# A change to a kernel

A Trainium2 kernel in Tile for eight cores. Each change is traced through the code before it is run; then its result is given, and at the end why.

## The inputs

From the reference program:

~~~python
D_MODEL = 1024
BATCH = 1
SEQ = 256
DEPTH = 2
CHUNK = 64
HEAD_DIM = 64
EPS = 1e-6
ATTN_HEADS = 8
ATTN_WIDTH = ATTN_HEADS * HEAD_DIM
LEFT_CHUNKS = 8
BAND_CHUNKS = LEFT_CHUNKS + 1
BAND_LEN = BAND_CHUNKS * CHUNK
MAX_REL = 128
REL_TABLE = MAX_REL + CHUNK
SSM_WIDTH = D_MODEL // 4
SSM_GROUP = 16
SSM_GROUPS = SSM_WIDTH // SSM_GROUP
SSM_STATE = 64
DT_MIN = 1e-3
DT_MAX = 1e-1
RET_HEADS = 4
RET_WIDTH = RET_HEADS * HEAD_DIM
ROPE_BASE = 10000.0
MIX_WIDTH = ATTN_WIDTH + SSM_WIDTH + RET_WIDTH
IN_WIDTH = 3 * ATTN_WIDTH + SSM_WIDTH + 4 * RET_WIDTH
N_GROUPS = 4
EXPERTS_PER_GROUP = 8
N_EXPERTS = N_GROUPS * EXPERTS_PER_GROUP
TOP_K = 2
EXPERT_FF = 256
kernel_name = "hybrid_streaming_encoder_hmoe"
~~~

The reference program's inputs, by name, type and shape, before any split over the cores:

~~~text
x: bfloat16 [1, 256, 1024]
c: bfloat16 [1, 1024]
norm1_g: bfloat16 [2, 1024]
norm2_g: bfloat16 [2, 1024]
w_ada: bfloat16 [2, 1024, 6144]
b_ada: bfloat16 [2, 6144]
w_in: bfloat16 [2, 1024, 2816]
attn_rel_bias: bfloat16 [2, 8, 192]
ssm_a_re: bfloat16 [2, 16, 64]
ssm_a_im: bfloat16 [2, 16, 64]
ssm_log_dt: bfloat16 [2, 16]
ssm_b_re: bfloat16 [2, 16, 64, 16]
ssm_b_im: bfloat16 [2, 16, 64, 16]
ssm_c_re: bfloat16 [2, 16, 16, 64]
ssm_c_im: bfloat16 [2, 16, 16, 64]
ssm_d: bfloat16 [2, 256]
ssm_w_glu: bfloat16 [2, 256, 256]
ssm_b_glu: bfloat16 [2, 256]
ret_gn_g: bfloat16 [2, 256]
w_out: bfloat16 [2, 1024, 1024]
moe_w_group: bfloat16 [2, 1024, 4]
moe_b_group: bfloat16 [2, 4]
moe_w_expert: bfloat16 [2, 1024, 32]
moe_b_expert: bfloat16 [2, 32]
moe_w_gate: bfloat16 [2, 32, 1024, 256]
moe_w_up: bfloat16 [2, 32, 1024, 256]
moe_w_down: bfloat16 [2, 32, 256, 1024]
final_g: bfloat16 [1024]
~~~

## The kernel

This version passes the check below. Parts that the changes do not touch are left out, as marked.

~~~python
import math
import numpy as np
import ml_dtypes
import concourse.bass as bass
from concourse import mybir
BF = mybir.dt.bfloat16
F32 = mybir.dt.float32
I32 = mybir.dt.int32
E = mybir.EngineType
A = mybir.ActivationFunctionType
O = mybir.AluOpType
X = mybir.AxisListType.X
RG = [list(range(8))]
CORES = ("core_a", "core_b", "hbm")
EPS = 1e-6
MAGIC = 12582912.0
C1 = 6.28125
C2 = 2.0 * math.pi - C1
TWO_PI = 6.2831845
CAP = 64
def input_shard_spec():
    return {
# ... lines 23 to 51 left out
    lg = np.log1p(-np.exp2(-5.0 - np.arange(4)))
# ... lines 53 to 60 left out
def kernel(tc, ins, outs):
# ... lines 62 to 66 left out
    scr = nc.dram_tensor("rb_scratch", [2, 512], BF)
    pid = nc.sync.partition_id()
    V, S, G, PE, SP = nc.vector, nc.scalar, nc.gpsimd, nc.tensor, nc.sync
    sync = mybir.DependencyInfo(mybir.DependencyClass.Sync, mybir.DependencyReason.DATA)
    def tt(o, a, b, op, e=None):
        return (e or V).tensor_tensor(out=o, in0=a, in1=b, op=op)
    def ts(o, a, s1, op0, s2=None, op1=None, e=None):
        kw = {} if op1 is None else dict(op1=op1)
        return (e or V).tensor_scalar(out=o, in0=a, scalar1=s1, scalar2=s2, op0=op0, **kw)
    def stt(o, a, s, b, op0, op1):
        return V.scalar_tensor_tensor(out=o, in0=a, scalar=s, in1=b, op0=op0, op1=op1)
    with (
# ... lines 79 to 82 left out
    ):
        def ps(dt=F32, name="ps"):
            return pm.tile([128, 512 if dt == F32 else 1024], dt, name=name, tag="ps")
        modp = [kp.tile([128, 8, n], F32, name=f"modp{i}") for i, n in enumerate((16, 32, 16, 32))]
        yts = [kp.tile([128, 2, 32], BF, name=f"yts{l}") for l in range(2)]
        h2k = [[kp.tile([128, 2, 512], BF, name=f"h2k{l}{j}") for j in range(2)] for l in range(2)]
        msk = [kp.tile([128, 2, 4], BF, name=f"msk{l}") for l in range(2)]
        cwk = [kp.tile([128, 2, 4], BF, name=f"cwk{l}") for l in range(2)]
        mrv = [[kp.tile([128, 8, 64], BF, name=f"mrv{l}{j}") for j in range(4)] for l in range(2)]
        prv = [[kp.tile([128, 8, 64], BF, name=f"prv{l}{j}") for j in range(4)] for l in range(2)]
        hT1 = [[kp.tile([128, 4, 256], BF, name=f"hT1_{l}{j}") for j in range(2)] for l in range(2)]
        fin = [kp.tile([128, 2, 256], BF, name=f"fin{j}") for j in range(4)]
        wrt = kp.tile([128, 8, 2, 36], BF, name="wrt")
        shared = [wrt[:]] + [t[:] for t in modp + yts + sum(prv, []) + sum(h2k, []) + msk + cwk + sum(mrv, []) + hT1[0] + hT1[1] + fin]
        with tc.collective(replica_groups=RG, shared_outs=shared, sems=len(shared)) as cc:
            nsem = [0]
            def xchg(dst, src, **kw):
                sem = cc.sems[nsem[0]]
                nsem[0] += 1
                inc = cc.remote_dma_broadcast_einops(dst, src, remote_sem=sem, **kw)
                cc.wait_inc(sem, inc, acquire=[dst])
            paced = []
            WINDOW = 6
            def pload(o, i):
                d = SP.dma_start(out=o, in_=i)
                if len(paced) >= WINDOW:
                    tc.add_manual_dep(d.ins, paced[-WINDOW].ins.name, sync, reason="pace")
                paced.append(d)
                return d
            ccol = kp.tile([128, 1], BF, name="ccol")
            SP.dma_start(out=ccol[:], in_=ins["c"][:, :].rearrange("o p -> p o"))
            wada = kp.tile([128, 6144], BF, name="wada", tag="wada")
            SP.dma_start(out=wada[:, 0:2048], in_=ins["w_ada"][0, :, 0:2048])
            xown = kp.tile([32, 1024], BF, name="xown")
            cst = kp.tile([128, 768], BF, name="cst")
            SP.dma_start(out=cst[:, 0:256], in_=cst_d[:, 0:256])
            SP.dma_start(out=xown[:], in_=ins["x"][0, bass.ds(pid * 32, 32), :])
            rb = kp.tile([2, 192], BF, name="rb")
            bgl = kp.tile([1, 2, 256], BF, name="bgl")
            are = kp.tile([128, 2], BF, name="are")
            aim = kp.tile([128, 2], BF, name="aim")
            ldt = kp.tile([128, 2], BF, name="ldt")
# ... lines 125 to 129 left out
            dmy = kp.tile([128, 4], F32, name="dmy")
            epst = kp.tile([128, 1], F32, name="epst")
            V.memset(dmy[:], 0.0)
            econ = kp.tile([128, 2], F32, name="econ")
            G.memset(econ[:], math.e)
            V.memset(epst[:], EPS)
            nhalf = kp.tile([128, 2], F32, name="nhalf")
            V.memset(nhalf[:], -0.5)
            onesrow = kp.tile([1, 32], BF, name="onesrow")
            V.memset(onesrow[:], 1.0)
            bbs = [kp.tile([128, 2, 128], BF, name=f"bb{l}") for l in range(2)]
            for l in range(2):
                V.memset(bbs[l][:], 0.0)
            cb = kp.tile([32, 2, 2, 128], BF, name="cb")
# ... lines 144 to 146 left out
            perm = kp.tile([128, 128], BF, name="perm")[:]
            anti = kp.tile([128, 128], BF, name="anti")[:]
            masked = kp.tile([1, 128], BF, name="masked")
            V.memset(masked[:], 0.0)
            V.memset(masked[:, 0:64], -30000.0)
            row64 = kp.tile([1, 64], BF, name="row64")
            V.memset(row64[:], 1.0)
            trow = kp.tile([128, 256], BF, name="trow")[:]
            slot = kp.tile([128, 4 * CAP], BF, name="slot")[:]
            full = kp.tile([128, 128], BF, name="full")[:]
            tri = kp.tile([128, 128], BF, name="tri")[:]
            G.iota(trow, pattern=[[1, 256]], base=0, channel_multiplier=0, allow_small_or_imprecise_dtypes=True)
            win = [kp.tile([128, 8, 448], BF, name="win", tag="win")]
# ... lines 160 to 176 left out
            rowsA = kp.tile([96, 128], BF, name="rowsA")
            SP.dma_start(out=rowsA[:], in_=ins["b_ada"][:, :].rearrange("l (j p) -> (l j) p", p=128))
            rowsB = kp.tile([40, 128], BF, name="rowsB")
# ... lines 180 to 183 left out
            rbx = kp.tile([2, 512], BF, name="rbx")
            hk = [kp.tile([128, 384], BF, name=f"hk{l}") for l in range(2)]
            br = kp.tile([128, 2, 2, 16], BF, name="br")
            dd = kp.tile([32, 2], BF, name="dd")
            dec = kp.tile([128, 384], BF, name="dec")
            wrs = kp.tile([128, 2, 36], BF, name="wrs")
            gng = kp.tile([128, 2, 32], BF, name="gng")
            gnh = kp.tile([128, 2, 32], F32, name="gnh")
            mod = kp.tile([128, 96], F32, name="mod")
            bada = kp.tile([128, 96], F32, name="bada")
            gvec = kp.tile([128, 40], F32, name="gvec")
            scal = kp.tile([128, 4, 8], F32, name="scal")
            cond = kp.tile([128, 1], BF, name="cond")
            small = lambda nm: kp.tile([128, 2], F32, name=nm)
            mark = {}
            fills = []
            def fill():
                if fills:
                    next(fills[0], None)
            def mod_send(i, w, c0, n, split=None, e=None):
                p = ps(name="pmod")
                def mm(a, b):
                    for j in range(a, b):
                        PE.matmul(p[:, j:j + 1], lhsT=w[:, (c0 % 48 + j) * 128:(c0 % 48 + j + 1) * 128],
                                  rhs=cond[:], start=True, stop=True)
                mm(0, split or n)
                m = kp.tile([128, n], F32, name=f"mods{i}")
                def go():
                    if split:
                        mm(split, n)
                    last = S.copy(out=m[:], in_=p[:, 0:n]) if e is S else V.tensor_copy(m[:], p[:, 0:n])
                    xchg(modp[i][:], m[:], repeat="R p f -> S p R f")
                    return last
                return go
            def mod_recv(i, c0, n):
                V.tensor_reduce(out=mod[:, c0:c0 + n], in_=modp[i][:].rearrange("p r j -> p j r"), axis=X, op=O.add)
                fill()
                tt(mod[:, c0:c0 + n], mod[:, c0:c0 + n], bada[:, c0:c0 + n], O.add)
                fill()
            def make_scale(l, which):
                sc = mod[:, l * 48 + which * 24 + 8: l * 48 + which * 24 + 16]
                stt(scal[:, l * 2 + which, :], sc, 1.0, gvec[:, which * 16 + l * 8: which * 16 + l * 8 + 8], O.add, O.mult)
                fill()
                return scal[:, l * 2 + which, :], mod[:, l * 48 + which * 24: l * 48 + which * 24 + 8]
            def warm(n):
                pw = ps(name="pw")
                for i in range(n):
                    PE.matmul(pw[:, 0:256], lhsT=ident, rhs=cst[:, 0:256], start=(i == 0), stop=(i == n - 1))
            def norm(xT, scale_shift, outs_bf, nwarm=0, r_first=False, reload=A.Exp, pre=None):
                sq = wk.tile([128, 8, 32], BF, name="nsq")
# ... lines 234 to 242 left out
                m = wk.tile([128, 32], F32, name="nms")
                S.activation(out=m[:], in_=p[:, 0:32], func=A.Sqrt, bias=epst[:])
                xs = wk.tile([128, 8, 32], F32, name="nxs")
                r = wk.tile([128, 32], F32, name="nrs")
# ... lines 247 to 264 left out
                xr = [wk.tile([128, 4, 32], F32, name=f"nxr{j}") for j in range(2)]
# ... lines 266 to 276 left out
            def send_h1(l, xT, reload=A.Exp, pre=None):
                def ss():
                    if l == 0:
                        mod_recv(0, 0, 16)
                    else:
                        return sc1
                    return make_scale(l, 0)
                h1b = [kp.tile([128, 4, 32], BF, name=f"h1b{l}{j}") for j in range(2)]
                last = norm(xT, ss, [t[:] for t in h1b], nwarm=(24 if l == 0 else 10), r_first=(l == 0), reload=reload, pre=pre)
                for j in range(2):
                    xchg(hT1[l][j][:], h1b[j][:], repeat="R p k t -> S p k (R t)")
                return last
            cosT, ssA, ssB = [], [], []
            def ssm_tables(l, inter=iter(())):
                for _ in ssm_tables2(l, inter):
                    pass
                return tabfin[0]
            tabfin = []
            def ssm_tables2(l, inter=iter(())):
                c2 = kp.tile([128, 512], BF, name=f"cosT{l}")
                s2 = kp.tile([128, 512], BF, name=f"sinA{l}")
                s3 = kp.tile([128, 512], BF, name=f"sinB{l}")
                jobs = [(c2[:, 0:256], 0.25), (s2[:, 0:256], 0.0)]
                fs = [wk.tile([128, 256], F32, name=f"scf256{i}", tag=f"scf256{i}") for i in range(2)]
                ks = [wk.tile([128, 256], F32, name=f"sck256{i}", tag=f"sck256{i}") for i in range(2)]
# ... lines 302 to 315 left out
                def fin():
                    G.tensor_copy(c2[:, 256:512], c2[:, 0:256])
                    ts(s2[:, 256:512], s2[:, 0:256], -1.0, O.mult, e=G)
                    G.tensor_copy(s3[:, 0:256], s2[:, 0:256])
                    G.tensor_copy(s3[:, 256:512], s2[:, 0:256])
                tabfin.append(fin)
            def ssm_weights(l):
                bb = bbs[l]
                t1 = wk.tile([128, 2, 16], F32, name="bt1")
                t2 = wk.tile([128, 2, 16], F32, name="bt2")
                ts(t1[:], br[:, l], wr[:, l:l + 1], O.mult)
                ts(t2[:], br[:, l], wi[:, l:l + 1], O.mult)
                for g in range(2):
                    q = slice(g * 64, (g + 1) * 64)
                    o = bb[q].rearrange("p j (c f) -> p j c f", c=4)[:, :, :, g * 16:(g + 1) * 16]
                    four = lambda x: x.unsqueeze(1).to_broadcast([64, 4, 16])
                    tt(o[:, 0], four(t1[q, 0, :]), four(t2[q, 1, :]), O.subtract)
                    tt(o[:, 1], four(t1[q, 1, :]), four(t2[q, 0, :]), O.add)
            def ssm_weights_t(l):
                bb = bbs[l]
                p = ps(BF)
                bT = kp.tile([128, 256], BF, name=f"bT{l}")
# ... lines 338 to 341 left out
                cT = kp.tile([128, 3, 32], BF, name=f"cT{l}")
# ... lines 343 to 348 left out
            def ssm_skip(l):
                p = ps()
                PE.matmul(p[:, 0:32], lhsT=rep4[:], rhs=dgo[l][:], start=True, stop=True)
                dg = kp.tile([128, 32], BF, name=f"dg{l}")
                return dg, lambda: V.tensor_copy(dg[:], p[:, 0:32])
            def attn_bias(l):
                p = ps()
                PE.matmul(p[:, 0:256], lhsT=anti, rhs=hk[l][:, 128:384], start=True, stop=False)
                PE.matmul(p[:, 256:512], lhsT=anti, rhs=hk[l][:, 0:256], start=False, stop=False)
                for c in (64, 448):
                    PE.matmul(p[:, c:c + 64], lhsT=masked[:], rhs=row64[:], start=False, stop=(c == 448))
                b = kp.tile([128, 512], BF, name=f"bias{l}")
                if l == 0:
                    S.copy(out=b[:], in_=p[:])
                else:
                    V.tensor_copy(b[:], p[:])
                return b
            S.activation(out=dmy[0:1, 0:1], in_=dmy[0:1, 1:2], func=A.Tanh)
            th = kp.tile([128, 1], F32, name="cth")
            S.activation(out=th[:], in_=ccol[:], func=A.Tanh, scale=0.5)
            cf = kp.tile([128, 1], F32, name="cf")
# ... lines 370 to 381 left out
            def behind(x):
                def ld(o, i):
                    d = SP.dma_start(out=o, in_=i)
                    tc.add_manual_dep(d.ins, x.ins.name, sync, reason="behind the exchange")
                return ld
            load_win(0, behind(last), range(2, 5))
            SP.dma_start(out=wada[:, 2048:3072], in_=ins["w_ada"][0, :, 2048:3072])
            xT = kp.tile([128, 8, 32], F32, name="xT0")
# ... lines 390 to 393 left out
            def rows_in():
                pT = ps(BF)
                PE.transpose(pT[:, 0:96], rowsA[:], ident[0:96, 0:96])
                PE.transpose(pT[:, 96:136], rowsB[:], ident[0:40, 0:40])
                mark["pT"] = pT
# ... lines 399 to 441 left out
            def load_rbb():
                G.dma_start(out=rbb[:, :, 0:4], in_=ins["moe_b_group"][:, :].unsqueeze(0))
                G.dma_start(out=rbb[:, :, 4:36], in_=ins["moe_b_expert"][:, :].unsqueeze(0))
# ... lines 445 to 480 left out
            rbb = kp.tile([1, 2, 36], BF, name="rbb")
            def load_wada(l, c0, n, after=None):
                for c in range(c0, c0 + n, 1024):
                    d = pload(wada[:, c:c + 1024], ins["w_ada"][l, :, c:c + 1024])
                    if after is not None:
                        tc.add_manual_dep(d.ins, after.ins.name, sync, reason="behind the exchange")
            def load_mid(l, hook=None):
                wr = kp.tile([96, 1024], BF, name="wor", tag="wor")
                wo = kp.tile([128, 2, 1024], BF, name="wo", tag="wo")
                wg = kp.tile([128, 2, 256], BF, name="wglu", tag="wglu")
                pload(wr[0:64, :], ins["w_out"][l, bass.ds(pid * 64, 64), :])
                pload(wr[64:96, :], ins["w_out"][l, bass.ds(pid * 32 + 768, 32), :])
                if hook is not None:
                    hook()
                pload(wg[:], ins["ssm_w_glu"][l].rearrange("(q h) f -> q h f", h=2))
                for h in range(2):
                    pload(wo[:, h, :], ins["w_out"][l, 512:768].rearrange("(q h) f -> q h f", h=2)[:, h, :])
                return wr, wo, wg
            mguA = kp.tile([128, 4, 8, 2, 256], BF, name="mgu")
            mdA = kp.tile([128, 4, 2, 1024], BF, name="md")
# ... lines 501 to 518 left out
            rep4 = kp.tile([32, 128], BF, name="rep4")
            dgo = [kp.tile([32, 32], BF, name=f"dgo{l}") for l in range(2)]
            def pool_tables(part):
                if part == 1:
                    G.affine_select(out=tri, in_=full, pattern=[[1, 128]], compare_op=O.is_ge, fill=0.0, base=0, channel_multiplier=-1)
                    G.iota(slot, pattern=[[0, 4], [1, CAP]], base=1, channel_multiplier=0, allow_small_or_imprecise_dtypes=True)
                    return
                G.tensor_copy(rep4[:].rearrange("p (c m) -> p c m", c=4), ident[0:32, 0:32].unsqueeze(1).to_broadcast([32, 4, 32]))
                for l in range(2):
                    ts(dgo[l][:], ident[0:32, 0:32], dd[:, l:l + 1], O.mult, e=G)
# ... lines 529 to 532 left out
            def mixers(l, hT, w, send):
                def rhs(k):
                    return hT[k // 4][:, k % 4, :]
# ... lines 536 to 538 left out
                def proj(p_, n, c, k0):
                    for k in range(k0, k0 + 4):
                        PE.matmul(p_[0:n, 0:256], lhsT=w[:, k, c:c + n], rhs=rhs(k), start=(k == 0), stop=(k == 7))
                proj(prq, 128, 128, 0)
                def proj_u(k0):
                    for k in range(k0, k0 + 4):
                        PE.matmul(pu[(k % 4) * 32:(k % 4 + 1) * 32, 0:256], lhsT=w[:, k, 416:448], rhs=rhs(k),
                                  start=(k < 4), stop=(k >= 4))
                proj_u(0)
                proj(prq, 128, 128, 4)
                rq = wk.tile([128, 256], BF, name="rq")
# ... lines 550 to 554 left out
                u_ = wk.tile([128, 256], BF, name="u_")
# ... lines 556 to 565 left out
                r0 = wk.tile([128, 256], BF, name="r0")
                r1 = wk.tile([128, 256], BF, name="r1")
                tt(r0[:], rq[:], ct, O.mult)
                tt(r1[:], psw[:, 0:256], st, O.mult)
                q_ = wk.tile([64, 256], BF, name="q_")
                k_ = wk.tile([64, 256], BF, name="k_")
                b_ = wk.tile([128, 512], BF, name="b_", tag="b_")
# ... lines 573 to 578 left out
                qr = wk.tile([64, 256], BF, name="qr")
                kr = wk.tile([64, 256], BF, name="kr")
# ... lines 581 to 583 left out
                z0 = wk.tile([128, 512], BF, name="z0", tag="z0")
                z1 = wk.tile([128, 512], BF, name="z1", tag="z1")
                z = wk.tile([128, 512], BF, name="z", tag="z")
                x0 = wk.tile([128, 512], BF, name="x0", tag="x0")
                x1 = wk.tile([128, 512], BF, name="x1", tag="x1")
# ... lines 589 to 593 left out
                def token_major(i):
                    for k in range(8):
                        PE.matmul(ptm[:, i * 256:i * 256 + 160], lhsT=rhs(k)[:, i * 128:(i + 1) * 128],
                                  rhs=w[:, k, 256:416], start=(k == 0), stop=(k == 7))
# ... lines 598 to 606 left out
                innf = wk.tile([128, 384], F32, name="innf")
# ... lines 608 to 620 left out
                def scan(j):
                    c = slice(j * 256, (j + 1) * 256)
                    V.tensor_tensor_scan(out=z[:, c], data0=rr[:, l:l + 1].to_broadcast([128, 256]),
                                         data1=pz[:, c], initial=0.0, op0=O.mult, op1=O.add)
                inn = wk.tile([128, 384], BF, name="inn")
                tt(inn[:], innf[:], dec[:], O.mult, e=G)
                mx = wk.tile([128, 2], F32, name="mx")
                V.reduce_max(out=mx[:, 0:1], in_=pssc[:, 0:128], axis=X, negate=True)
                V.reduce_max(out=mx[:, 1:2], in_=pssc[:, 256:512], axis=X, negate=True)
                P_ = wk.tile([128, 384], BF, name="P_")
                sm = wk.tile([128, 2], F32, name="sm")
# ... lines 632 to 634 left out
                dgs = wk.tile([128, 2, 128], BF, name="dgs")
                V.reciprocal(out=sm[:], in_=sm[:])
                scan(1)
                vv = wk.tile([128, 2, 160], BF, name="vv")
                S.copy(out=vv[:], in_=ptm3[:, :, 0:160])
                gt = wk.tile([128, 2, 32], F32, name="gt")
# ... lines 641 to 645 left out
                gg = wk.tile([128, 2, 32], F32, name="gg")
# ... lines 647 to 651 left out
                mv = wk.tile([128, 2, 2], F32, name="mv")
                st6 = [wk.tile([128, 6], F32, name=f"st6{i}") for i in range(2)]
                vr = wk.tile([128, 2], F32, name="vr")
                rs = wk.tile([128, 2], F32, name="rs")
# ... lines 656 to 670 left out
                PT = wk.tile([128, 384], BF, name="PT")
# ... lines 672 to 678 left out
                yr = wk.tile([128, 2, 32], F32, name="yr")
                for i in range(2):
                    stt(yr[:, i, :], pyr[:, i * 64:i * 64 + 32], mv[:, i, 0:1], gt[:, i, :], O.subtract, O.mult)
                yg = wk.tile([128, 2, 32], BF, name="yg")
# ... lines 683 to 692 left out
                ycat = wk.tile([96, 256], BF, name="ycat")
# ... lines 694 to 699 left out
                py = ps(name="py")
# ... lines 701 to 705 left out
                ysT = wk.tile([32, 256], BF, name="ysT")
# ... lines 707 to 709 left out
            yb = kp.tile([128, 8, 32], BF, name="yb")
            for l in range(2):
                def send(src):
                    xchg(yts[l][:], src[:], rearrange="R (p h) (S t) -> S (R p) h t", sizes=dict(p=16, t=32, h=2))
                ycat = mixers(l, hT1[l], win[l], send)
                wor, wo, wglu = mid
                for j in range(4):
# ... lines 717 to 721 left out
                    psrc = wk.tile([128, 2, 8, 32], BF, name="psrc", tag=f"psrc{j}")
                    mark["ys"] = (V.tensor_copy if j % 2 == 0 else S.copy)(out=psrc[:].rearrange("p k s t -> p (k s t)"), in_=pa[:])
                    xchg(prv[l][j][:].rearrange("p r (k t) -> p r k t", k=2), psrc[:], rearrange="R p k S t -> S p R k t")
                for c in chunks[16:28]:
                    d = pload(*c)
                    tc.add_manual_dep(d.ins, mark["ys"].ins.name, sync, reason="behind the exchange")
                shh = wk.tile([128, 8], BF, name="shh")
                shl = wk.tile([128, 8], BF, name="shl")
                s_, sh_ = scal[:, l * 2 + 1, :], mod[:, l * 48 + 24: l * 48 + 32]
                def mod_mid():
                    mod_recv(1 + 2 * l, 16 + 48 * l, 32)
                    make_scale(l, 1)
                    V.tensor_copy(shh[:], sh_)
                    tt(shl[:], sh_, shh[:], O.subtract)
# ... lines 736 to 741 left out
                ysh = wk.tile([128, 2, 32], F32, name="ysh")
# ... lines 743 to 747 left out
                def psum_in(j, r0=0):
                    for r in range(r0, 8):
                        PE.matmul(po[j // 2][:, (j % 2) * 64:(j % 2 + 1) * 64], lhsT=ident, rhs=prv[l][j][:, r, :],
                                  start=(j % 2 == 0 and r == 0), stop=(j == 3 and r == 7))
                sg = wk.tile([128, 64], F32, name="sg")
                S.activation(out=sg[:], in_=pg[:, 0:64], func=A.Tanh, scale=0.5)
                ys2 = wk.tile([128, 2, 32], BF, name="ys2")
                stt(ys2[:], sg[:].rearrange("p (a b) -> p a b", a=2), 1.0, ysh[:], O.add, O.mult)
                S.activation(out=dmy[0:1, 0:1], in_=sg[0:1, 0:1], func=A.Sqrt, scale=0.0)
                psum_in(0)
                psum_in(1)
# ... lines 759 to 768 left out
                for hl in (shh, shl):
                    for k in range(8):
                        PE.matmul(pc[0:32, 0:36], lhsT=hl[:, k:k + 1].to_broadcast([128, 32]), rhs=wrt[:, k, l, :],
                                  start=False, stop=(hl is shl and k == 7))
                pcs = wk.tile([32, 36], F32, name="pcs")
                xT1 = kp.tile([128, 8, 32], F32, name=f"x1T{l}")
                qs = [slice(4 * j, 4 * j + 4) for j in range(2)]
                for j in range(2):
                    g1 = mod[:, l * 48 + 16 + 4 * j: l * 48 + 20 + 4 * j].unsqueeze(2).to_broadcast([128, 4, 32])
                    tt(xT1[:, qs[j]], po[j][:, 0:128].rearrange("p (k t) -> p k t", k=4), g1, O.mult)
                    tt(xT1[:, qs[j]], xT1[:, qs[j]], xT[:, qs[j]], O.add)
                sq = wk.tile([128, 8, 32], BF, name="nsq")
                pn = ps(name="pn")
                pt = ps(name="pt")
                for j in range(2):
# ... lines 784 to 786 left out
                    for k in range(4 * j, 4 * j + 4):
                        PE.matmul(pn[:, 0:32], lhsT=ones, rhs=sq[:, k, :], start=(k == 0), stop=(k == 7))
                S.copy(out=pcs[:], in_=pc[0:32, 0:36])
                xs = wk.tile([128, 8, 32], F32, name="nxs")
                xh = wk.tile([128, 8, 32], BF, name="xh")
                xl = wk.tile([128, 8, 32], BF, name="xl")
                for j in range(2):
                    tt(xs[:, qs[j]], xT1[:, qs[j]], s_[:, qs[j]].unsqueeze(2).to_broadcast([128, 4, 32]), O.mult)
                for j in range(2):
                    V.tensor_copy(xh[:, qs[j]], xs[:, qs[j]])
                for j in range(2):
                    tt(xl[:, qs[j]], xs[:, qs[j]], xh[:, qs[j]], O.subtract)
                m = wk.tile([128, 33], F32, name="nmr")
                S.activation(out=m[0:32, 32:33], in_=pt[0:32, 0:1], func=A.Sqrt, bias=epst[0:32, :])
                S.activation(out=m[:, 0:32], in_=pn[:, 0:32], func=A.Sqrt, bias=epst[:])
                r = wk.tile([32, 1], F32, name="nrr")
                V.reciprocal(out=r[:], in_=m[0:32, 32:33])
                S.activation(out=dmy[0:1, 1:2], in_=m[0:1, 0:1], func=A.Exp, scale=0.0)
                pr = ps(name="pr")
                for k in range(8):
                    PE.matmul(pr[0:32, 0:36], lhsT=xh[:, k, :], rhs=wrt[:, k, l, :], start=(k == 0), stop=False)
                for k in range(8):
                    PE.matmul(pr[0:32, 0:36], lhsT=xl[:, k, :], rhs=wrt[:, k, l, :], start=False, stop=(k == 7))
                warm(4)
                h2b = kp.tile([128, 8, 32], BF, name=f"h2b{l}")
                xr = [wk.tile([128, 4, 32], F32, name=f"nxr{j}") for j in range(2)]
                mb = m[:, 0:32].unsqueeze(1).to_broadcast([128, 4, 32])
                shb = [sh_[:, q].unsqueeze(2).to_broadcast([128, 4, 32]) for q in qs]
                tt(xr[0][:], shb[0], mb, O.mult)
                tt(xr[1][:], shb[1], mb, O.mult, e=G)
                tt(h2b[:, qs[0]], xr[0][:], xs[:, qs[0]], O.add)
                tt(h2b[:, qs[1]], xr[1][:], xs[:, qs[1]], O.add, e=G)
                lg = wk.tile([32, 36], F32, name="lg")
                stt(lg[:], pr[0:32, 0:36], r[:], pcs[:], O.mult, O.add)
                gm = wk.tile([32, 8], F32, name="gm")
                V.reduce_max(out=gm[:, 0:1], in_=lg[:, 0:4], axis=X)
                mk = wk.tile([32, 4], F32, name="mk")
                ts(mk[:], lg[:, 0:4], gm[:, 0:1], O.is_ge, -1.0, O.add)
                em = wk.tile([32, 4, 8], F32, name="em")
                stt(em[:], mk[:].unsqueeze(2).to_broadcast([32, 4, 8]), 1e30,
                    lg[:, 4:36].rearrange("p (g e) -> p g e", g=4), O.mult, O.add)
                em2 = em[:].rearrange("p g e -> p (g e)")
                ts(gm[:, 1:2], gm[:, 0:1], -1.0, O.mult)
                m8 = wk.tile([32, 8], F32, name="m8")
# ... lines 831 to 834 left out
                h2t = [wk.tile([32, 512], BF, name=f"h2t{j}") for j in range(2)]
                mks = kp.tile([32, 32], BF, name=f"mks{l}")
                ts(mks[:], em2, m8[:, 1:2], O.is_ge)
                xchg(msk[l][:], mks[:], rearrange="R (h p) (S e) -> S (R p) h e", sizes=dict(p=16, e=4))
                ts(gm[:, 4:5], m8[:, 0:1], -1.0, O.mult)
                warm(7)
                ge = wk.tile([32, 4], F32, name="ge")
                ee = wk.tile([32, 32], F32, name="ee")
                last = S.activation(out=h2t[0][:], in_=pk[0][0:32, 0:512], func=A.Copy, scale=r[:])
                xchg(h2k[l][0][:], h2t[0][:], repeat="R (h p) f -> S (R p) h f", sizes=dict(p=16))
                ts(h2t[1][:], pk[1][0:32, 0:512], r[:], O.mult)
                xchg(h2k[l][1][:], h2t[1][:], repeat="R (h p) f -> S (R p) h f", sizes=dict(p=16))
                S.activation(out=ge[:], in_=lg[:, 0:4], func=A.Exp, bias=gm[:, 1:2], accum_out=gm[:, 2:3])
                S.activation(out=ee[:], in_=em2, func=A.Exp, bias=gm[:, 4:5])
                S.activation(out=dmy[0:1, 2:3], in_=ee[0:1, 0:1], func=A.Silu, scale=0.0)
                for c in chunks[28:]:
                    d = pload(*c)
                    tc.add_manual_dep(d.ins, last.ins.name, sync, reason="behind the exchange")
                if l == 0:
                    wada = kp.tile([128, 6144], BF, name="wada", tag="wada")
                    win.append(kp.tile([128, 8, 448], BF, name="win", tag="win"))
# ... lines 856 to 863 left out
                warm(6)
                sl = wk.tile([128, 8], F32, name="sl")
                oh = wk.tile([128, 2, 4, CAP], BF, name="oh")
                def one_hot(h):
                    tt(oh[:, h], slot.rearrange("p (e c) -> p e c", e=4),
                       sl[:, h * 4:h * 4 + 4].unsqueeze(2).to_broadcast([128, 4, CAP]), O.is_equal)
                tt(sl[:], pp[:, 0:8], mk8, O.mult)
                one_hot(0)
                one_hot(1)
                cw = wk.tile([32, 32], F32, name="cw")
                stt(cw[:], em2, m8[:, 1:2], ee[:], O.is_ge, O.mult)
                V.reduce_sum(out=gm[:, 3:4], in_=cw[:], axis=X)
                tt(gm[:, 3:4], gm[:, 3:4], gm[:, 2:3], O.mult)
                ov = wk.tile([128, 1], F32, name="ov")
                V.reduce_max(out=ov[:], in_=pp[:, 8:12], axis=X)
                V.reciprocal(out=gm[:, 3:4], in_=gm[:, 3:4])
                ovi = wk.tile([128, 1], I32, name="ovi")
                ts(ovi[:], ov[:], float(CAP) + 0.5, O.is_gt)
                cwb = kp.tile([32, 32], BF, name=f"cwb{l}")
                ts(cwb[:], cw[:], gm[:, 3:4], O.mult)
                xchg(cwk[l][:], cwb[:], rearrange="R (h p) (S e) -> S (R p) h e", sizes=dict(p=16, e=4))
                pgt = [ps(name=f"pgt{j}") for j in range(4)]
# ... lines 886 to 892 left out
                hc = [wk.tile([128, 2, 256], BF, name=f"hc{j}", tag=("b_", "z0", "z1", "z")[j]) for j in range(4)]
                for j in range(4):
                    o, i_ = hc[j][:].rearrange("p a b -> p (a b)"), pgt[j][:]
                    if j % 2 == 1:
                        V.tensor_copy(o, i_)
                    else:
                        S.copy(out=o, in_=i_)
                flag = nc.values_load(ovi[0:1, 0:1], engines=[E.PE, E.DVE, E.Activation, E.SP, E.Pool],
                                      min_val=0, max_val=1, skip_runtime_bounds_check_because="a comparison gives 0 or 1")
                woh = wk.tile([128, 2, 4, CAP], BF, name="woh")
                ohT = wk.tile([128, 2, 256], BF, name="ohT")
                def scatter_matrix():
                    for h in range(2):
                        tt(woh[:, h], oh[:, h], cwk[l][:, h, :].unsqueeze(2).to_broadcast([128, 4, CAP]), O.mult, e=G)
                    pot = ps(BF, name="pot")
                    for a in range(2):
                        for h in range(2):
                            PE.transpose(pot[:, (a * 2 + h) * 128:(a * 2 + h + 1) * 128],
                                         woh[:, h, 2 * a:2 * a + 2, :].rearrange("p e c -> p (e c)"), ident)
                    for a in range(2):
                        S.copy(out=ohT[:, a, :].rearrange("p (s h q) -> p h s q", s=8, h=2),
                               in_=pot[:, a * 256:(a + 1) * 256].rearrange("p (h s q) -> p h s q", h=2, s=8))
                def gate_up(e, between=None):
                    gu = moew[e][0]
                    pgu = ps(name="pgu")
                    for k in range(8):
                        if k == 4 and between is not None:
                            between()
                        for q in range(2):
                            for ft in range(2):
                                PE.matmul(pgu[:, q * 128 + ft * CAP:q * 128 + (ft + 1) * CAP],
                                          lhsT=gu[:, k, q, ft * 128:(ft + 1) * 128],
                                          rhs=hc[k // 2][:, k % 2, e * CAP:(e + 1) * CAP],
                                          start=(k == 0 and q == 0 and ft == 0), stop=(k == 7 and q == 1 and ft == 1))
                    a0 = wk.tile([128, 128], F32, name="a0", bufs=2)
                    S.activation(out=a0[:], in_=pgu[:, 0:128], func=A.Silu)
                    a1 = wk.tile([128, 2, CAP], BF, name="a1", bufs=3)
                    tt(a1[:].rearrange("p a b -> p (a b)"), a0[:], pgu[:, 128:256], O.mult)
                    return a1
                def down(a, pair, py2):
                    for n in range(2):
                        for i in range(2):
                            for ft in range(2):
                                PE.matmul(py2[n][i * CAP:(i + 1) * CAP, :], lhsT=pair[i][:, ft, :],
                                          rhs=moew[2 * a + i][1][:, ft, n * 512:(n + 1) * 512],
                                          start=(ft == 0), stop=(ft == 1))
                def y_evac(py2, a):
                    y_ = [wk.tile([128, 512], BF, name=f"yy{a}{n}", tag=("x0", "x1", "scf2560", "sck2560")[a * 2 + n]) for n in range(2)]
                    V.tensor_copy(y_[0][:], py2[0][:])
                    S.copy(out=y_[1][:], in_=py2[1][:])
                    return y_
                def scatter(y_, a, acc):
                    for m in range(8):
                        PE.matmul(acc[m // 2][:, (m % 2) * 256:(m % 2 + 1) * 256],
                                  lhsT=y_[m // 4][:, (m % 4) * 128:(m % 4 + 1) * 128], rhs=ohT[:, a, :],
                                  start=(a == 0 and m % 2 == 0), stop=(a == 1 and m % 2 == 1))
                hTf = kp.tile([128, 8, 2, 128], BF, name="hTf")
                def overflow(acc):
                    ovw = wk.tile([128, 2, 4], F32, name="ovw")
                    ts(ovw[:].rearrange("p h e -> p (h e)"), sl[:], float(CAP) + 0.5, O.is_gt)
                    tt(ovw[:], ovw[:], cwk[l][:], O.mult)
                    for a in range(2):
                        pz = ps(BF, name="pz")
                        for k in range(4):
                            for h in range(2):
                                PE.transpose(pz[:, (k * 2 + h) * 128:(k * 2 + h + 1) * 128],
                                             h2k[l][a][:, h, k * 128:(k + 1) * 128], ident)
                        V.tensor_copy(hTf[:, 4 * a:4 * a + 4].rearrange("p k h q -> p (k h q)"), pz[:])
                    with tc.For_i(0, 4, 1) as e:
                        one = bass.ds(e, 1)
                        aT = wk.tile([128, 2, 8, 2, 16], BF, name="aT")
                        for h in range(2):
                            pgu = ps(name="pgu")
                            for k in range(8):
                                PE.matmul(pgu[:], lhsT=hTf[:, k, h, :], rhs=mguA[:, one, k].rearrange("p o a f -> p (o a f)"),
                                          start=(k == 0), stop=(k == 7))
                            o0 = wk.tile([128, 256], F32, name="o0")
                            o1 = wk.tile([128, 256], BF, name="o1")
                            S.activation(out=o0[:], in_=pgu[:, 0:256], func=A.Silu)
                            stt(o1[:], o0[:], ovw[:, h, one], pgu[:, 256:512], O.mult, O.mult)
                            pz = ps(BF, name="pz")
                            for ft in range(2):
                                PE.transpose(pz[:, ft * 128:(ft + 1) * 128], o1[:, ft * 128:(ft + 1) * 128], ident)
                            V.tensor_copy(aT[:, :, :, h, :], pz[:, 0:256].rearrange("p (f s q) -> p f s q", f=2, s=8))
                        for ft in range(2):
                            for m in range(8):
                                PE.matmul(acc[m // 2][:, (m % 2) * 256:(m % 2 + 1) * 256],
                                          lhsT=mdA[:, one, ft, m * 128:(m + 1) * 128].rearrange("p o f -> p (o f)"),
                                          rhs=aT[:, ft].rearrange("p s h q -> p (s h q)"), start=False, stop=False)
# ... lines 982 to 986 left out
                if l == 0:
                    for _ in tab1:
                        break
                a_2 = gate_up(2)
                down(0, (a_0, a_1), py2)
                y0 = y_evac(py2, 0)
                scatter_matrix()
                acc = []
                def scatter0():
                    acc.extend(ps(name=f"acc{j}") for j in range(4))
                    scatter(y0, 0, acc)
                if l == 0:
                    for _ in tab1:
                        pass
                    ssm_weights(1)
                a_3 = gate_up(3)
                scatter0()
                with tc.If(flag > 0):
                    overflow(acc)
                py3 = [ps(name=f"py3{n}") for n in range(2)]
                down(1, (a_2, a_3), py3)
                y1 = y_evac(py3, 1)
                scatter(y1, 1, acc)
                if l == 0:
                    go = mod_send(2, wada, 48, 16)
                g2o = l * 48 + 40
                xT2 = kp.tile([128, 8, 32], F32, name=f"x2T{l}")
                for j in range(4):
                    msrc = wk.tile([128, 2, 8, 32], BF, name=f"msrc{j}", tag=f"msrc{j % 2}", bufs=2)
                    src = acc[j][:].rearrange("p (k s t) -> p k s t", k=2, s=8)
                    if j % 2 == 0:
                        last = tt(msrc[:], src, mod[:, g2o + 2 * j:g2o + 2 * j + 2].unsqueeze(2).unsqueeze(3).to_broadcast([128, 2, 8, 32]), O.mult)
                    else:
                        for k in range(2):
                            m = 2 * j + k
                            if m == 7:
                                last = ts(msrc[:, k], src[:, k], mod[:, g2o + m:g2o + m + 1], O.mult)
                            else:
                                S.activation(out=msrc[:, k], in_=src[:, k], func=A.Copy, scale=mod[:, g2o + m:g2o + m + 1])
                    xchg(mrv[l][j][:].rearrange("p r (k t) -> p r k t", k=2), msrc[:], rearrange="R p k S t -> S p R k t")
                if l == 0:
                    go()
                    tabfin[1]()
                    def pl2(o, i):
                        d = pload(o, i)
                        tc.add_manual_dep(d.ins, last.ins.name, sync, reason="behind the exchange")
                    pl2(hk[1][:], hks[1])
                    load_wada(1, 2048, 4096)
                if l == 0:
                    ssmw.append(ssm_weights_t(1))
                warm(6)
                S.activation(out=dmy[0:1, 2:3], in_=msrc[0:1, 1, 0, 0:1], func=A.Sqrt, scale=0.0)
                sqf = wk.tile([128, 8, 32], BF, name="nsq") if l == 1 else None
                for j in range(2):
                    pz = ps(name="pz")
                    for i in range(2):
                        for r in range(8):
                            PE.matmul(pz[:, i * 64:(i + 1) * 64], lhsT=ident, rhs=mrv[l][2 * j + i][:, r, :],
                                      start=(i == 0 and r == 0), stop=(i == 1 and r == 7))
                    tt(xT2[:, 4 * j:4 * j + 4, :], pz[:, 0:128].rearrange("p (k t) -> p k t", k=4), xT1[:, 4 * j:4 * j + 4, :], O.add)
                    if l == 1:
                        q = slice(4 * j, 4 * j + 4)
                        S.activation(out=sqf[:, q], in_=xT2[:, q], func=A.Square)
                        tt(yb[:, q], xT2[:, q], gvec[:, 32 + 4 * j:36 + 4 * j].unsqueeze(2).to_broadcast([128, 4, 32]), O.mult)
                if l == 0:
                    mod_recv(2, 48, 16)
                    sc1 = make_scale(1, 0)
                xT = xT2
                if l == 0:
                    last = send_h1(1, xT)
                    load_win(1, pl2, range(5, 9))
                    bias.append(attn_bias(1))
                    skips.append(ssm_skip(1))
                    skips[1][1]()
                    warm(6)
                    mid = load_mid(1)
                    moew, chunks = moe_chunks(1)
# ... lines 1064 to 1067 left out
            def ytr_(j):
                for k in range(4):
                    PE.transpose(pys[j][0:32, k * 128:(k + 1) * 128], yb[:, 4 * j + k, :], ident)
# ... lines 1071 to 1074 left out
            rf = wk.tile([32, 2], F32, name="rf")
            S.activation(out=rf[:, 0:1], in_=pn[0:32, 0:1], func=A.Sqrt, bias=epst[0:32, :])
            V.reciprocal(out=rf[:, 1:2], in_=rf[:, 0:1])
            yo = [kp.tile([32, 256], BF, name=f"yo{j}") for j in range(4)]
# ... lines 1079 to 1088 left out
~~~

## The check

Each version is built for the chip and then run in the instruction-level simulator with its race detector on. The run must end, and the outputs must be finite and agree with the reference within bounds. A version can fail by a data race, a semaphore race, a deadlock, NaN or inf, wrong values, a read of memory that it has not written, or a refusal by the build. The simulator fills memory that was never written with NaN and refuses most reads of bytes that still belong to an earlier tile. Tile gives a tile its slot at its first write; tiles of one tag take their slots in the order in which the code first writes them, while other ready work may be reordered; a deadlock over slots is found when the kernel is built.

## Change 1, to the kernel above

~~~diff
--- before.py
+++ after.py
@@ -807,17 +807,17 @@
                     PE.matmul(pr[0:32, 0:36], lhsT=xh[:, k, :], rhs=wrt[:, k, l, :], start=(k == 0), stop=False)
                 for k in range(8):
                     PE.matmul(pr[0:32, 0:36], lhsT=xl[:, k, :], rhs=wrt[:, k, l, :], start=False, stop=(k == 7))
-                warm(4)
+                warm(2)
                 h2b = kp.tile([128, 8, 32], BF, name=f"h2b{l}")
                 xr = [wk.tile([128, 4, 32], F32, name=f"nxr{j}") for j in range(2)]
                 mb = m[:, 0:32].unsqueeze(1).to_broadcast([128, 4, 32])
                 shb = [sh_[:, q].unsqueeze(2).to_broadcast([128, 4, 32]) for q in qs]
                 tt(xr[0][:], shb[0], mb, O.mult)
                 tt(xr[1][:], shb[1], mb, O.mult, e=G)
+                lg = wk.tile([32, 36], F32, name="lg")
+                stt(lg[:], pr[0:32, 0:36], r[:], pcs[:], O.mult, O.add)
                 tt(h2b[:, qs[0]], xr[0][:], xs[:, qs[0]], O.add)
                 tt(h2b[:, qs[1]], xr[1][:], xs[:, qs[1]], O.add, e=G)
-                lg = wk.tile([32, 36], F32, name="lg")
-                stt(lg[:], pr[0:32, 0:36], r[:], pcs[:], O.mult, O.add)
                 gm = wk.tile([32, 8], F32, name="gm")
                 V.reduce_max(out=gm[:, 0:1], in_=lg[:, 0:4], axis=X)
                 mk = wk.tile([32, 4], F32, name="mk")
@@ -826,7 +826,6 @@
                 stt(em[:], mk[:].unsqueeze(2).to_broadcast([32, 4, 8]), 1e30,
                     lg[:, 4:36].rearrange("p (g e) -> p g e", g=4), O.mult, O.add)
                 em2 = em[:].rearrange("p g e -> p (g e)")
-                ts(gm[:, 1:2], gm[:, 0:1], -1.0, O.mult)
                 m8 = wk.tile([32, 8], F32, name="m8")
                 V.max(out=m8[:], in_=em2)
                 pk = [ps(BF, name=f"pk{j}") for j in range(2)]
@@ -836,6 +835,7 @@
                 mks = kp.tile([32, 32], BF, name=f"mks{l}")
                 ts(mks[:], em2, m8[:, 1:2], O.is_ge)
                 xchg(msk[l][:], mks[:], rearrange="R (h p) (S e) -> S (R p) h e", sizes=dict(p=16, e=4))
+                ts(gm[:, 1:2], gm[:, 0:1], -1.0, O.mult)
                 ts(gm[:, 4:5], m8[:, 0:1], -1.0, O.mult)
                 warm(7)
                 ge = wk.tile([32, 4], F32, name="ge")
@@ -861,12 +861,12 @@
                 PE.matmul(pp[:, 4:8], lhsT=full, rhs=msk[l][:, 0, :], start=False, stop=False)
                 PE.matmul(pp[:, 8:12], lhsT=full, rhs=msk[l][:, 0, :], start=False, stop=False)
                 PE.matmul(pp[:, 8:12], lhsT=full, rhs=msk[l][:, 1, :], start=False, stop=True)
-                warm(6)
+                warm(4)
                 sl = wk.tile([128, 8], F32, name="sl")
                 oh = wk.tile([128, 2, 4, CAP], BF, name="oh")
                 def one_hot(h):
                     tt(oh[:, h], slot.rearrange("p (e c) -> p e c", e=4),
-                       sl[:, h * 4:h * 4 + 4].unsqueeze(2).to_broadcast([128, 4, CAP]), O.is_equal)
+                       sl[:, h * 4:h * 4 + 4].unsqueeze(2).to_broadcast([128, 4, CAP]), O.is_equal, e=(G if h else V))
                 tt(sl[:], pp[:, 0:8], mk8, O.mult)
                 one_hot(0)
                 one_hot(1)
@@ -1001,10 +1001,10 @@
                     ssm_weights(1)
                 a_3 = gate_up(3)
                 scatter0()
+                py3 = [ps(name=f"py3{n}") for n in range(2)]
+                down(1, (a_2, a_3), py3)
                 with tc.If(flag > 0):
                     overflow(acc)
-                py3 = [ps(name=f"py3{n}") for n in range(2)]
-                down(1, (a_2, a_3), py3)
                 y1 = y_evac(py3, 1)
                 scatter(y1, 1, acc)
                 if l == 0:
@@ -1019,10 +1019,7 @@
                     else:
                         for k in range(2):
                             m = 2 * j + k
-                            if m == 7:
-                                last = ts(msrc[:, k], src[:, k], mod[:, g2o + m:g2o + m + 1], O.mult)
-                            else:
-                                S.activation(out=msrc[:, k], in_=src[:, k], func=A.Copy, scale=mod[:, g2o + m:g2o + m + 1])
+                            last = S.activation(out=msrc[:, k], in_=src[:, k], func=A.Copy, scale=mod[:, g2o + m:g2o + m + 1])
                     xchg(mrv[l][j][:].rearrange("p r (k t) -> p r k t", k=2), msrc[:], rearrange="R p k S t -> S p R k t")
                 if l == 0:
                     go()
~~~

### Trace

1. The hunks in the diff's order.
 - `warm(4)` becomes `warm(2)`: one `ps` tile, two matmuls.
 - `lg` and its `stt` move ahead of the two `h2b` adds: `pr`, `r`, `pcs`, `lg`.
 - The write of `gm[:, 1:2]` moves below the `msk` exchange.
 - `warm(6)` becomes `warm(4)`.
 - `one_hot(1)` moves to GpSimd: `slot`, `sl`, `oh[:, 1]`.
 - `py3` and `down(1, ...)` move ahead of `tc.If`: two `ps` tiles now live across the block.
 - Column m=7 goes to ScalarE, and `last` is now set for every k of odd j.

2. Warm calls. With n=2, i=0 has `start` true and i=1 has `stop` true; with n=4, i=0 and i=3. `pw` is still one tile per call and nobody reads its values, so data and allocation order stay the same.

3. Does the moved `lg` read something not yet made? `pr` is finished by the `xl` loop with `stop=(k == 7)`; `r` comes from `V.reciprocal(out=r[:], in_=m[0:32, 32:33])`; `pcs` from `S.copy(out=pcs[:], in_=pc[0:32, 0:36])`. All three stand earlier. The operands are one PSUM tensor, one SBUF tensor and a pointer scalar, so only one tensor input comes from PSUM. VectorE now waits for `pr` before `h2b[:, qs[0]]`. The `pr` matmuls need `xh`, `xl`, `wrt` and not `h2b`, so no cycle forms.

4. Does anyone read `gm[:, 1:2]` before its new place? The printed reader is the `ge` activation with `bias=gm[:, 1:2]`, after the exchanges. The source `gm[:, 0:1]` is written once; later writes go to columns 1 to 4. Of the lines left out here, the diff shows `V.max` and `pk`; the other two are unseen. The new write precedes the `ge` activation in code, so that read has its dependency.

5. `one_hot(1)` on GpSimd. All operands are SBUF: `slot` bf16, `sl` fp32 with a zero-step broadcast, `oh[:, 1]` bf16. PSUM is read only by `tt(sl[:], pp[:, 0:8], mk8, O.mult)`, which stays on VectorE. GpSimd already takes mixed fp32 and bf16 in `tt(inn[:], innf[:], dec[:], O.mult, e=G)`; the new element is `is_equal`. The Trainium skill does not list the ALU ops GpSimd accepts, so a small refusal risk remains. Halves h=0 and h=1 are disjoint, 256 elements each.
 Is the GpSimd chain into `woh` exposed to the eight cores running apart? The Trainium skill's GPSIMD page warns of reads from partitions that another core wrote; here `oh[:, 1]` is written and read on the same 128 partitions, core k on its own 16, and Tile tracks the dependency as well.
 Could GpSimd block a send that peers need? `one_hot(1)` needs `msk` from all cores; each core's `msk` send needs only `mks`, which precedes it. Within one layer, no core's `msk` depends on a peer's `one_hot`.

6. PSUM slots at the new `down`. The tag has at most 8 banks; the pool line is left out. `gate_up(3)` writes `pgu`, released once `a1` is made. Then `acc0..3` take 4 and `py3` 2, making 6. `py2` was drained by `y_evac(py2, 0)` and `pot` by the `ohT` copies.
 Does `overflow` fit in what remains? Its a=0 `pz` is read by the `hTf` copy and released; likewise a=1. In the loop, `pgu` is finished by the `stt` into `o1` before the transposes write `pz`; `pz` is finished by the `aT` copy before h=1. One free slot is enough, and eight banks leave two.
 Could slots be tied to a fixed rotation? Before the change, `acc` took 4 and `overflow` took 2+4 tiles, ten over eight banks with `acc` held, so a fixed rotation could not have built. Slots come from the free ones, and trips e=0 to 3 reuse the same code.

7. Data across the block. `down(1)` reads `a_2`, `a_3`, and `moew[2]`, `moew[3]`, all complete before the old place too. `a1` has `bufs=3`: `a_3` reuses `a_0`'s slot after `down(0)`. `py3` sits in banks of its own, so its `start=(ft == 0)` cannot clear bits of `acc`. In each `py3` bank i=0 covers partitions 0-63 and i=1 covers 64-127, different quadrants. `acc` keeps its order: start at a=0, `overflow` with `start=False`, then `scatter(y1, 1, acc)` after it. `y1` stays after the block, so its tags keep their write order.

8. Column m=7. ScalarE reads `acc[3]` in PSUM and writes bf16 to SBUF with a `[128,1]` fp32 scale, the form already used for m=2, 3, 6. After the loop `last` is the j=3, k=1 activation. The `pl2` load of `hk[1]` waits on it, and it depends on `acc` and `mod`, never on that load. The `mrv` exchange still follows both writes of `msrc`, with the same `cc.sems` index.

9. Weighing: no certain fault was found. The riskiest access is `py3` held across `overflow`, closed by `V.tensor_copy(aT[:, :, :, h, :], ...)` and the `stt` into `o1`, which free each bank before the next is needed. Behind it come the pool size and the GpSimd `is_equal`. The forecast is that the version should pass.

Verdict before the run: it passes the check (chance of passing: 87 in 100).

### Result

The version was refused by the build.

~~~text
AssertionError: tensor_tensor on nc.gpsimd: is_equal with in0 dt.bfloat16, in1 dt.float32 and out dt.bfloat16 has no Pool-engine datapath: with a floating-point out the Pool engine runs only pow, or add, subtract and mult on floating-point inputs (neuron-cc: NCC_IBIR766 "the Pool engine only supports pow/add/subtract/mult for float TensorTensor", or NCC_IXCG966 / NCC_IXCG083 when in0 is a 32- or 64-bit integer); use nc.vector.tensor_tensor
~~~

## Trying a fix

Step 5 named this risk. In the message, `in0 dt.bfloat16` is `slot`, `in1 dt.float32` is `sl`, and `out dt.bfloat16` is `oh[:, 1]`; NCC_IBIR766 refuses `is_equal` there. Only `e=(G if h else V)` sets it off, so `one_hot(1)` returns to VectorE; the other printed `e=G` calls multiply or add.

~~~diff
--- before.py
+++ after.py
@@ -867,5 +867,5 @@
                 def one_hot(h):
                     tt(oh[:, h], slot.rearrange("p (e c) -> p e c", e=4),
-                       sl[:, h * 4:h * 4 + 4].unsqueeze(2).to_broadcast([128, 4, CAP]), O.is_equal, e=(G if h else V))
+                       sl[:, h * 4:h * 4 + 4].unsqueeze(2).to_broadcast([128, 4, CAP]), O.is_equal)
                 tt(sl[:], pp[:, 0:8], mk8, O.mult)
                 one_hot(0)
~~~

Both halves of `oh` come from VectorE again, as in the passing kernel, so no comparison reaches the Pool engine. The rest of the change stays and has not yet run. Its main risk is `py3` held across `overflow`: four `acc` banks and two `py3` banks leave two, likely of eight, where one suffices. The exchanges and the accumulation order are unchanged, so a pass is likely. Chance of passing: 88 in 100.

The patched version deadlocked.

~~~text
concourse.bass_interp.DeadlockException: Deadlock detected!
Tile pz_1277 (needed by I-1273, BassTileConditionalBlock from kernel.py::1006) is waiting for a slot of tag 'ps' of pool 'mm' (bufs=8); only 6 of that tag's slots are held (by acc0_1251, acc1_1252, acc2_1253, acc3_1254, py30_1263, py31_1264), but this control-flow block can't start until as many are free as its body uses.
If the tiles on a line above must be live at the same time, raise bufs= for their tag or give some of them another tag.
Core 0, ins I-1362, InstTensorCopy from kernel.py::941 deadlocked waiting for instruction I-1273, BassTileConditionalBlock from kernel.py::1006 to start in instruction I-1362
Core 0, ins I-1363, InstTensorCopy from kernel.py::942 deadlocked waiting for instruction I-1273, BassTileConditionalBlock from kernel.py::1006 to start in instruction I-1363
[cut]
~~~

### A second try, on top of the first

The first fault is gone: the build now passes the Pool comparison, and a deadlock that it hid shows. The conditional block from line 1006 waits at `pz_1277` for tag 'ps': of `bufs=8`, six are held by `acc0` to `acc3` and `py30`, `py31`. Eight less six leaves two, and the block starts only when as many are free as its body uses, so it uses more than two. With `acc` alone held, four sufficed in the passing kernel. `py3` is freed by the two copies of `y_evac(py3, 1)`, at lines 941 and 942, which stand after the block and wait for it. Moving `down` ahead without them closed this cycle. The copies must precede the block; the gain of an early `down` then stays.

~~~diff
--- before.py
+++ after.py
@@ -1004,7 +1004,7 @@
                 py3 = [ps(name=f"py3{n}") for n in range(2)]
                 down(1, (a_2, a_3), py3)
+                y1 = y_evac(py3, 1)
                 with tc.If(flag > 0):
                     overflow(acc)
-                y1 = y_evac(py3, 1)
                 scatter(y1, 1, acc)
                 if l == 0:
~~~

Both `py3` banks are drained before the block, which then sees four free slots, the number that the passing kernel gave it. `y1` lives in the SBUF tags `scf2560` and `sck2560`, which `overflow` does not name, and their earlier readers in `tab1` stand before this point. `scatter(y1, 1, acc)` still follows the block. What remains is a fault in a left-out line or in the other hunks, which have not yet run to the end. Chance of passing: 91 in 100.

The patched version passed the check.

The run confirms both moves and shows that the block can start once `py3` is drained; no chip ran it. The patch cures both faults. It gives up `one_hot(1)` on GpSimd. The first try's "where one suffices" was false: two were not enough. Its "no comparison reaches the Pool engine" goes too far: `affine_select` on `G` still compares with `O.is_ge`, and only the `tensor_tensor` comparison left that engine. "The copies must precede the block" is too strong, since fewer `ps` tiles in `overflow` would also do. The readers in `tab1` were guessed from left-out lines.

## Why change 1 failed

The first rule comes from the message: with a floating-point out, the Pool engine's `tensor_tensor` runs only pow, or add, subtract and mult on floating-point inputs. The default of `tt` to `V` protected the line before. The second comes from the deadlock message, which says of this block that it can't start until as many of that tag's slots are free as its body uses. The old place of `py3`, after the block, protected that.

On a chip. The build refuses this version, so no program exists and nothing reaches a chip.

The trace in hindsight. Step 5 went wrong. It asked the right question and then closed it on "GpSimd already takes mixed fp32 and bf16 in `tt(inn[:], innf[:], dec[:], O.mult, e=G)`", leaving `is_equal` as "a small refusal risk". Mixed dtypes were shown by that line; the operation was not. Every printed `tt` with `e=G` uses `O.mult` or `O.add` (`inn`, `xr[1]`, `h2b`, `woh`). The printed comparisons in elementwise calls, such as `ts(mks[:], em2, m8[:, 1:2], O.is_ge)`, run on `V`; the one printed comparison on `G` is in `affine_select`, another instruction. The printed code gave a warning without stating the rule.

Step 6 went wrong too. Its count of eight slots with two left was right, but "One free slot is enough" followed the tiles' lifetimes inside `overflow` one by one. The block asks for its slots before it starts, and two were too few. Step 7 kept `y1` after the block without asking what would free `py3` before it.

Step 9 repeats both slips: it takes the banks to be freed in time inside the block, ranks `is_equal` behind that, and forecasts a pass. The patched version moves `y_evac(py3, 1)` ahead of the block and keeps the early `down`.

To carry over. When a `tensor_tensor` moves from VectorE to GpSimd, check the ALU operation itself against what the Pool engine runs for those input and output dtypes. A different operation already running there with the same dtypes is no evidence. When tiles come to be held across a control-flow block, compare the slots left free with what the block needs in order to start, and see that no release it needs stands behind it.
